# A change to a kernel

A Trainium2 kernel in Tile. Each change is traced through the code before it is run; then its result is given, and at the end why.

## The reference

~~~python
import math
import jax, jax.numpy as jnp
from jax import lax
import numpy as np
D_MODEL = 1024
BATCH = 1
SEQ = 512
DEPTH = 1
N_HEADS = 8
HEAD_DIM = 64
V_DIM = 2 * HEAD_DIM
QK_WIDTH = N_HEADS * 2 * HEAD_DIM
ATTN_WIDTH = N_HEADS * V_DIM
LRU_WIDTH = D_MODEL
LRU_BLOCKS = 8
LRU_BLOCK = LRU_WIDTH // LRU_BLOCKS
CONV_WIDTH = 4
LRU_C = 8.0
D_FF = 4 * D_MODEL
N_BUCKETS = 32
MAX_DISTANCE = 128
Q_BLOCK = 128
EPS = 1e-6
IN_WIDTH = 3 * QK_WIDTH // 2 * 0 + QK_WIDTH + QK_WIDTH + ATTN_WIDTH + 2 * LRU_WIDTH + 2 * D_MODEL
kernel_name = 'hybrid_diffattn_rglru_gated_block'
def rmsnorm(x, g):
    x32 = x.astype(jnp.float32)
    y = x32 * lax.rsqrt(jnp.mean(jnp.square(x32), axis=-1, keepdims=True) + EPS)
    return (y * g.astype(jnp.float32)).astype(x.dtype)
def rel_bucket(n):
    max_exact = N_BUCKETS // 2
    n = jnp.maximum(n, 0)
    nf = jnp.maximum(n, 1).astype(jnp.float32)
    large = max_exact + (jnp.log(nf / max_exact) / math.log(MAX_DISTANCE / max_exact)
                         * (N_BUCKETS - max_exact)).astype(jnp.int32)
    large = jnp.minimum(large, N_BUCKETS - 1)
    return jnp.where(n < max_exact, n, large)
def diff_attention(q, k, v, q_g, k_g, rel_bias, lam, subln_g, lambda_init):
    B, S = q.shape[0], q.shape[1]
    q = rmsnorm(q, q_g)
    k = rmsnorm(k, k_g)
    nb = S // Q_BLOCK
    qb = jnp.transpose(q.reshape(B, nb, Q_BLOCK, N_HEADS, 2, HEAD_DIM), (1, 0, 2, 3, 4, 5))
    k_pos = jnp.arange(S, dtype=jnp.int32)
    scale = HEAD_DIM ** -0.5
    bias_tab = rel_bias.astype(jnp.float32)
    def one_block(args):
        q_blk, blk = args
        q_pos = blk * Q_BLOCK + jnp.arange(Q_BLOCK, dtype=jnp.int32)
        rel = q_pos[:, None] - k_pos[None, :]
        bias = jnp.transpose(bias_tab[rel_bucket(rel)], (2, 0, 1))
        logits = jnp.einsum('bqhcd,bkhcd->bhcqk', q_blk, k).astype(jnp.float32) * scale
        logits = logits + bias[None, :, None]
        logits = jnp.where(rel >= 0, logits, -jnp.inf)
        p = jax.nn.softmax(logits, axis=-1)
        attn = p[:, :, 0] - lam * p[:, :, 1]
        return jnp.einsum('bhqk,bkhe->bqhe', attn.astype(v.dtype), v)
    out = lax.map(one_block, (qb, jnp.arange(nb, dtype=jnp.int32)))
    out = jnp.transpose(out, (1, 0, 2, 3, 4)).reshape(B, S, N_HEADS, V_DIM)
    out = rmsnorm(out, subln_g) * (1.0 - lambda_init)
    return out.reshape(B, S, ATTN_WIDTH)
def rg_lru_branch(xr, gr, conv_w, conv_b, w_a, b_a, w_x, b_x, lru_lambda):
    B, S, W = xr.shape
    gate = jax.nn.gelu(gr)
    xpad = jnp.pad(xr, ((0, 0), (CONV_WIDTH - 1, 0), (0, 0)))
    xc = conv_b
    for tap in range(CONV_WIDTH):
        xc = xc + xpad[:, tap:tap + S] * conv_w[tap]
    xblk = xc.reshape(B, S, LRU_BLOCKS, LRU_BLOCK)
    r = jax.nn.sigmoid(jnp.einsum('bsne,nef->bsnf', xblk, w_a) + b_a).reshape(B, S, W)
    i = jax.nn.sigmoid(jnp.einsum('bsne,nef->bsnf', xblk, w_x) + b_x).reshape(B, S, W)
    log_a = -LRU_C * r.astype(jnp.float32) * jax.nn.softplus(-lru_lambda.astype(jnp.float32))
    a = jnp.exp(log_a)
    mult = jnp.sqrt(-jnp.expm1(2.0 * log_a))
    b = mult * (i * xc).astype(jnp.float32)
    def combine(c1, c2):
        a1, b1 = c1
        a2, b2 = c2
        return a1 * a2, a2 * b1 + b2
    _, h = lax.associative_scan(combine, (a, b), axis=1)
    return (h.astype(xr.dtype)) * gate
def setup_inputs(seed: int = 0) -> dict:
    key = jax.random.key(seed)
    ks = jax.random.split(key, 24)
    f32 = jnp.float32
    nrm = lambda k, shape, scale: jax.random.normal(k, shape, f32) * scale
    gain = lambda k, shape: 1.0 + 0.05 * jax.random.normal(k, shape, f32)
    x = jax.random.normal(ks[0], (BATCH, SEQ, D_MODEL), f32)
    u = jax.random.uniform(ks[15], (DEPTH, LRU_WIDTH), f32, minval=0.9, maxval=0.999)
    a0 = u ** (1.0 / LRU_C)
    lru_lambda = jnp.log(a0) - jnp.log1p(-a0)
    return {
        'x': x,
        'norm_mix_g': gain(ks[1], (DEPTH, D_MODEL)),
        'w_in': nrm(ks[2], (DEPTH, D_MODEL, IN_WIDTH), D_MODEL ** -0.5),
        'q_norm_g': gain(ks[3], (DEPTH, HEAD_DIM)),
        'k_norm_g': gain(ks[4], (DEPTH, HEAD_DIM)),
        'lambda_q1': nrm(ks[5], (DEPTH, HEAD_DIM), 0.1),
        'lambda_k1': nrm(ks[6], (DEPTH, HEAD_DIM), 0.1),
        'lambda_q2': nrm(ks[7], (DEPTH, HEAD_DIM), 0.1),
        'lambda_k2': nrm(ks[8], (DEPTH, HEAD_DIM), 0.1),
        'subln_g': gain(ks[9], (DEPTH, V_DIM)),
        'conv_w': nrm(ks[10], (DEPTH, CONV_WIDTH, LRU_WIDTH), CONV_WIDTH ** -0.5),
        'conv_b': nrm(ks[11], (DEPTH, LRU_WIDTH), 0.02),
        'w_rg_a': nrm(ks[12], (DEPTH, LRU_BLOCKS, LRU_BLOCK, LRU_BLOCK), LRU_BLOCK ** -0.5),
        'b_rg_a': nrm(ks[13], (DEPTH, LRU_BLOCKS, LRU_BLOCK), 0.02),
        'w_rg_x': nrm(ks[14], (DEPTH, LRU_BLOCKS, LRU_BLOCK, LRU_BLOCK), LRU_BLOCK ** -0.5),
        'b_rg_x': nrm(ks[16], (DEPTH, LRU_BLOCKS, LRU_BLOCK), 0.02),
        'lru_lambda': lru_lambda,
        'w_proj_attn': nrm(ks[17], (DEPTH, ATTN_WIDTH, D_MODEL), ATTN_WIDTH ** -0.5),
        'w_proj_rnn': nrm(ks[18], (DEPTH, LRU_WIDTH, D_MODEL), LRU_WIDTH ** -0.5),
        'w_out': nrm(ks[19], (DEPTH, D_MODEL, D_MODEL), D_MODEL ** -0.5),
        'norm_mlp_g': gain(ks[20], (DEPTH, D_MODEL)),
        'w_up': nrm(ks[21], (DEPTH, D_MODEL, D_FF), D_MODEL ** -0.5),
        'w_down': nrm(ks[22], (DEPTH, D_FF, D_MODEL), D_FF ** -0.5),
        'rel_bias': nrm(ks[23], (N_BUCKETS, N_HEADS), 0.5),
    }
def reference(x, norm_mix_g, w_in, q_norm_g, k_norm_g, lambda_q1, lambda_k1, lambda_q2, lambda_k2,
              subln_g, conv_w, conv_b, w_rg_a, b_rg_a, w_rg_x, b_rg_x, lru_lambda,
              w_proj_attn, w_proj_rnn, w_out, norm_mlp_g, w_up, w_down, rel_bias):
    B, S, _ = x.shape
    offs = np.cumsum([QK_WIDTH, QK_WIDTH, ATTN_WIDTH, LRU_WIDTH, LRU_WIDTH, D_MODEL]).tolist()
    for l in range(DEPTH):
        lambda_init = 0.8 - 0.6 * math.exp(-0.3 * l)
        h = rmsnorm(x, norm_mix_g[l])
        proj = jnp.einsum('bsd,de->bse', h, w_in[l])
        q, k, v, xr, gr, g_attn, g_rnn = jnp.split(proj, offs, axis=-1)
        q = q.reshape(B, S, N_HEADS, 2, HEAD_DIM)
        k = k.reshape(B, S, N_HEADS, 2, HEAD_DIM)
        v = v.reshape(B, S, N_HEADS, V_DIM)
        lam = (jnp.exp(jnp.sum(lambda_q1[l].astype(jnp.float32) * lambda_k1[l].astype(jnp.float32)))
               - jnp.exp(jnp.sum(lambda_q2[l].astype(jnp.float32) * lambda_k2[l].astype(jnp.float32)))
               + lambda_init)
        attn_out = diff_attention(q, k, v, q_norm_g[l], k_norm_g[l], rel_bias, lam, subln_g[l], lambda_init)
        rnn_out = rg_lru_branch(xr, gr, conv_w[l], conv_b[l], w_rg_a[l], b_rg_a[l],
                                w_rg_x[l], b_rg_x[l], lru_lambda[l])
        y_attn = jnp.einsum('bse,ed->bsd', attn_out, w_proj_attn[l])
        y_rnn = jnp.einsum('bse,ed->bsd', rnn_out, w_proj_rnn[l])
        merged = jax.nn.sigmoid(g_attn) * y_attn + jax.nn.sigmoid(g_rnn) * y_rnn
        x = x + jnp.einsum('bsd,de->bse', merged, w_out[l])
        h2 = rmsnorm(x, norm_mlp_g[l])
        up = jnp.square(jax.nn.relu(jnp.einsum('bsd,df->bsf', h2, w_up[l])))
        x = x + jnp.einsum('bsf,fd->bsd', up, w_down[l])
    return x
_drawn_inputs = setup_inputs
def setup_inputs(seed=0):
    import zlib
    import numpy as np
    out = dict(_drawn_inputs(seed))
    spreads = {}
    factors = {'k_norm_g': 2.701, 'lambda_q1': 64.0, 'lambda_k2': 3.396, 'b_rg_a': 64.0, 'b_rg_x': 39.255}
    for name, (base, spread) in spreads.items():
        noise = np.random.default_rng([zlib.crc32(name.encode()), seed]).standard_normal(out[name].shape)
        drawn = base * np.exp(spread * noise) if base else spread * noise
        out[name] = __import__('jax').numpy.asarray(drawn.astype(out[name].dtype))
    for name, factor in factors.items():
        out[name] = (out[name] * factor).astype(out[name].dtype)
    return out
~~~

## The kernel

This version passes the check below. Parts that the changes do not touch are left out, as marked.

~~~python
import math
from contextlib import ExitStack
import numpy as np
import concourse.bass as bass
import concourse.tile as tile
from concourse import mybir
from concourse.masks import make_identity
from concourse._compat import with_exitstack
F32 = mybir.dt.float32
F32R = mybir.dt.float32r
I32 = mybir.dt.int32
AF = mybir.ActivationFunctionType
ALU = mybir.AluOpType
AX = mybir.AxisListType
ORDER = mybir.DependencyInfo(mybir.DependencyClass.NoSync, mybir.DependencyReason.DATA)
P = 128
S = 512
DM = 1024
NT = S // P
KT = DM // P
NH = 8
DFF = 4096
EPS = 1e-6
LAMBDA_INIT = 0.8 - 0.6 * math.exp(0.0)
NBUCKET = 32
TW = 640
MASKED = -1e30
C_CW, C_CB, C_BA, C_BX, C_LM, C_QG, C_KG, C_SG, C_G1, C_G2 = 0, 32, 40, 48, 56, 64, 65, 66, 67, 75
NSM = 83
@with_exitstack
def tile_block(ctx: ExitStack, tc: tile.TileContext, x, w_in, w_rga, w_rgx, w_pa, w_pr, w_o,
               w_up, w_dn, rel_bias, smalls, lamv, onehot, out):
    nc = tc.nc
    cp = ctx.enter_context(tc.tile_pool(name="cp", bufs=1))
    dp = ctx.enter_context(tc.tile_pool(name="dp", bufs=1, space=bass.MemoryType.DRAM))
    wp = ctx.enter_context(tc.tile_pool(name="wp", bufs=3))
    hp = ctx.enter_context(tc.tile_pool(name="hp", bufs=1))
    sm = ctx.enter_context(tc.tile_pool(name="sm", bufs=4))
    sm.tile([P, 16], F32, name="apart", bufs=1)
    es_ps = ExitStack()
    def psum_pool(name):
        es_ps.close()
        return es_ps.enter_context(tc.tile_pool(name=name, bufs=1, space=bass.MemoryType.PSUM, reuse_waits="tile"))
    pp = psum_pool("ppa")
    nb = {"acc": 3, "at": 5}
    last = {}
    class InOrder:
        def __init__(self, engine):
            self.engine = engine
        def __getattr__(self, op):
            f = getattr(self.engine, op)
            def go(*a, **k):
                ins = f(*a, **k)
                i = ins.ins if hasattr(ins, "ins") else ins
                if self.engine in last:
                    tc.add_manual_dep(i, last[self.engine], ORDER, reason="order")
                last[self.engine] = i.name
                return ins
            return go
    V, A, G, T = InOrder(nc.vector), InOrder(nc.scalar), InOrder(nc.gpsimd), nc.tensor
    def psum(tag):
        return pp.tile([P, 512], F32, tag=tag, name=tag, bufs=nb[tag])
    slots = [4]
    def weight_pair(shift, own=None):
        ts = [(own or wp).tile([P, 1024 + 64], F32R, tag=t, name=t, bufs=1 if own else 4) for t in ("whi", "wlo")]
        return [t[:, shift // 4:shift // 4 + 1024].rearrange("p (k c) -> p k c", k=4) for t in ts]
    class Weights:
        def __init__(self, ahead, raws):
            self.reqs, self.raw, self.units, self.shift = [], [], [], []
            self.pos, self.done, self.ahead, self.raws = 0, 0, ahead, raws
        def cols(self, w, c0, shift=0, k0=0, n=KT):
            for k0 in range(k0, k0 + n, 4):
                self.reqs.append((w[k0 // 4, c0 // 256], 4))
                self.shift.append(shift)
            return self
        def fetch(self):
            while len(self.raw) < min(len(self.reqs), len(self.units) + self.raws):
                src, a = self.reqs[len(self.raw)]
                raw = wp.tile([P, a, 1024 // a], F32, tag="wraw", name="wraw", bufs=2)
                nc.sync.dma_start(raw, src.rearrange("p (k c) -> p k c", k=a))
                self.raw.append(raw)
# ... lines 82 to 90 left out
            def rest():
                V.tensor_tensor(out=lo, in0=raw, in1=hi.bitcast(F32), op=ALU.subtract)
                self.raw[n] = None
                self.fetch()
# ... lines 95 to 98 left out
        def pump(self):
            if slots[0] > 0 and len(self.units) < min(len(self.reqs), self.pos + self.ahead):
                self.cast()
        def get(self):
            if len(self.units) == self.pos:
                self.cast()
            self.pos += 1
            return self.units[self.pos - 1]
        def free(self):
            slots[0] += 1
    def mm3(o, l, r, first, last):
        T.matmul(o, l[0], r[0], start=first, stop=False)
        T.matmul(o, l[0], r[1], start=False, stop=False)
        T.matmul(o, l[1], r[0], start=False, stop=last)
    def split(hi, lo, src, scale=None):
        if scale is None:
            A.copy(hi, src)
            V.tensor_tensor(out=lo, in0=src, in1=hi.bitcast(F32), op=ALU.subtract)
        else:
            A.activation(hi, src, AF.Copy, scale=scale)
            V.scalar_tensor_tensor(out=lo, in0=src, scalar=scale, in1=hi.bitcast(F32), op0=ALU.mult, op1=ALU.subtract)
# ... lines 120 to 156 left out
    def run(g):
        for _ in g:
            pass
    owed, going = [0.0], []
    def fill_in(filler, amount):
        owed[0] += amount
        while owed[0] > 0:
            got = next(filler, None)
            if got is None:
                owed[0] = 0.0
                break
            owed[0] -= got
    def chain(*gs):
        for g in gs:
            yield from g
    ident = cp.tile([P, P], F32, name="ident")
    make_identity(nc, ident)
    ones = cp.tile([P, 1], F32, name="ones")
    G.memset(ones, 1.0)
    mhalf = cp.tile([P, 16], F32, name="mhalf")
    G.memset(mhalf, -0.5)
    def rstd_of(dst, ss, n, width):
        t = sm.tile([P, width], F32, tag="ms", name="ms")
        V.tensor_scalar(out=t, in0=ss, scalar1=1.0 / n, scalar2=EPS, op0=ALU.mult, op1=ALU.add)
        G.tensor_tensor(out=dst, in0=t, in1=mhalf[:, :width], op=ALU.pow)
    class Halves:
        def __init__(self, name, skip):
            self.a = hp.tile([P, 14 * S + 16], F32R, tag="hT", name=name)[:, skip:skip + 14 * S].rearrange("p (k s) -> p k s", s=S)
            self.b = hp.tile([P, 2 * S + 48], F32R, tag="tail", name="tail")[:, :2 * S].rearrange("p (k s) -> p k s", s=S)
        def __getitem__(self, j):
            return Half(self, j)
    class Half:
        def __init__(self, both, j):
            self.both, self.j = both, j
        def __getitem__(self, at):
            k = 8 * self.j + at[1]
            return self.both.a[:, k, at[2]] if k < 14 else self.both.b[:, k - 14, at[2]]
    hT = Halves("hT", 16)
    smt = cp.tile([P, NSM], F32, name="smt")
    def h_act(k):
        return hT[0][:, k, :], hT[1][:, k, :]
    def h_tok(k, t):
        ts = slice(t * P, (t + 1) * P)
        return hT[0][:, k, ts], hT[1][:, k, ts]
    def tok_proj(bank, ws, t):
        b = bank[:, 256 * (t % 2):256 * (t % 2) + 256]
        for k in range(KT):
            w = ws[k // 4]
            mm3(b, h_tok(k, t), (w[0][:, k % 4, :], w[1][:, k % 4, :]), k == 0, k == KT - 1)
            if t == NT - 1 and k % 4 == 3:
                wa.free()
        wa.pump()
    OQ, OK_, OV, OX, OG, OGA, OGR = (j * DM for j in range(7))
# ... lines 210 to 232 left out
    stg = es_act.enter_context(tc.tile_pool(name="stg", bufs=1, side="right"))
    summed = [{p: dp.tile([P, 1024], F32, name=f"up{n}{p}") for p in ("M5", "M7", "M6", "M4")} for n in range(2, 8, 2)]
    def weight_sums(behind):
        t = stg.tile([P, 1024], F32, name="sum")
        G.tensor_copy(t[:, :1], behind[:, :1])
        for n in range(2, 8, 2):
            for blocks in (((0, None), (1, "M5"), (3, "M6"), (2, "M4")), ((1, None), (3, "M7"))):
                for b, p in blocks:
                    if p:
                        G.dma_start(t, w_up[n, b], accum_op=ALU.add)
                        G.dma_start(summed[n // 2 - 1][p], t)
                    else:
                        G.dma_start(t, w_up[n, b])
    es_act.enter_context(tc.tile_pool(name="pad", bufs=1, side="right")).tile([P, 24], F32, name="pad")
    actp = es_act.enter_context(tc.tile_pool(name="actp", bufs=16, side="right", reuse_waits="tile"))
    def unit(name, dt=F32R):
        return actp.tile([P, 2, S], dt, tag="unit", name=name)
    def gate_out(dst, j, ps, rb=None):
        u = unit("gate", F32)
        for c in range(2):
            src = ps[c]
            if rb is not None:
                src = u[:, c, :]
                V.tensor_tensor(out=src, in0=ps[c], in1=rb, op=ALU.mult)
            A.activation(u[:, c, :], src, AF.Tanh, scale=0.5)
            dst[2 * j + c] = u[:, c, :]
    with tc.tile_pool(name="p1", bufs=1) as p1:
        zero = p1.tile([P, 256], F32R, name="zero")
        V.memset(zero.bitcast(F32), 0.0)
        pw = psum("acc")
        I = InOrder(nc.tensor)
        for n in range(17):
            I.matmul(pw[:, :256], zero[:, :P], zero, start=True, stop=True)
        ssq = p1.tile([P, S], F32, name="ssq")
        xT = p1.tile([P, KT, S], F32, name="xT")
        hu = [p1.tile([P, KT, S], F32R, name=f"hu{z}", tag=f"hu{z}") for z in range(2)]
        raws = [[(wp if u else p1).tile([P, 4, 256], F32, name="wraw", tag="wraw", bufs=2) for u in range(2)] for z in range(2)]
        pieces = ((0, 1), (1, 2), (2, 4), (4, 6), (6, 8))
        def load_w(z, k0, k1):
            c0 = 256 * (k0 % 4)
            nc.sync.dma_start(raws[z][k0 // 4][:, k0 % 4:(k1 - 1) % 4 + 1, :],
                              w_in[k0 // 4, OGA // 256 + z][:, c0:c0 + 256 * (k1 - k0)].rearrange("p (k c) -> p k c", c=256))
        warm = cp.tile([P, 1], F32, name="warm")
# ... lines 276 to 285 left out
        ws = [[weight_pair(64) for u in range(2)] for z in range(2)]
        ps = [[psum("at"), psum("at")] for z in range(2)]
        for k0, k1 in pieces:
            u, kk = k0 // 4, slice(k0 % 4, (k1 - 1) % 4 + 1)
# ... lines 290 to 296 left out
            for k in range(k0, k1):
                sq = ssq if k == 0 else p1.tile([P, S], F32, tag="sq", name="sq", bufs=2)
# ... lines 299 to 301 left out
        def two(k, zs=(0, 1)):
            for z in zs:
                for c in range(2):
                    w = ws[z][k // 4]
                    cs = slice(c * P, (c + 1) * P)
                    mm3(ps[z][c], (w[0][:, k % 4, cs], w[1][:, k % 4, cs]), (hu[0][:, k, :], hu[1][:, k, :]), k == 0, k == KT - 1)
        for k in range(6):
            two(k)
        slots[0] = 2
        pr = psum("at")
        for t in range(NT):
            T.matmul(pr[:, t:t + 1], ssq[:, t * P:(t + 1) * P], ones, start=True, stop=True)
        rs = sm.tile([P, NT], F32, tag="rs4", name="rs4")
# ... lines 315 to 318 left out
        rb = p1.tile([P, S], F32, name="rb")
# ... lines 320 to 339 left out
    qg = cp.tile([P, 1], F32, name="qg")
    V.tensor_scalar(out=qg, in0=smt[:, C_QG:C_QG + 1], scalar1=0.125, scalar2=None, op0=ALU.mult)
    kg = smt[:, C_KG:C_KG + 1]
    sg = cp.tile([P, 1], F32, name="sg")
    V.tensor_scalar(out=sg, in0=smt[:, C_SG:C_SG + 1], scalar1=1.0 - LAMBDA_INIT, scalar2=None, op0=ALU.mult)
    hb = cp.tile([P, 16], F32, name="hb")
    V.tensor_scalar(out=hb, in0=smt[:, C_BA:C_BA + 16], scalar1=0.5, scalar2=None, op0=ALU.mult)
    lneg = cp.tile([P, 1], F32, name="lneg")
    sp = cp.tile([P, 2, KT], F32, name="sp")
    tdram = dp.tile([NH, TW], F32, name="tdram")
    trep = [dp.tile([1, P * TW], F32, name=f"trep{h}", tag=f"trep{h}") for h in range(NH)]
    rdram = dp.tile([NH, S], F32, name="rdram")
    es_at = ExitStack()
    wk = es_at.enter_context(tc.tile_pool(name="wk", bufs=1, reuse_waits="tile"))
    t2 = {n: wk.tile([P, 2], F32, name=n) for n in ("ls", "le")}
    t8 = [wk.tile([P, KT], F32, name=n) for n in ("ab", "e", "den", "s", "s2", "po", "tmp", "mxl")]
    wk.tile([P, 32], F32, name="apart2")
    halves = slice(0, 64), slice(64, P)
    toep = {}
    def toep_in(h):
        toep[h] = wk.tile([P, S], F32, tag="toep", name="toep", bufs=3)
        t0 = trep[h][0:1, :]
        nc.sync.dma_start(toep[h], bass.AP(tensor=t0.tensor, offset=t0.offset + 127, ap=[[TW - 1, P], [1, S]]))
    kl = [wk.tile([P, 2, S], F32R, tag=f"kl{n}", name=f"kl{n}") for n in range(3)]
# ... lines 364 to 366 left out
    PT = []
    for half in range(2):
        PT.append([wk.tile([P, 2 + 2 * half, 256], F32R, name=f"pt{half}{z}", tag=f"pt{half}{z}") for z in range(2)])
        for z in range(2):
            G.memset(PT[half][z][:, 1 + 2 * half, 0:P].bitcast(F32), 0.0)
    wk.tile([P, 16], F32, name="apart")
    def work(name):
        return wk.tile([P, S], F32, tag="pe", name=name, bufs=5)
    def bias_table():
# ... lines 376 to 381 left out
        rb = sm.tile([64, 32], F32, name="rbt", tag="rbt", bufs=1)
# ... lines 383 to 386 left out
        for (c0, n), o in zip(parts, ohs):
            ps = psum("at")
            T.matmul(ps[:32, :n], rb, o[:64, :n], start=True, stop=True)
            tb = work("tb")
# ... lines 391 to 399 left out
    def lam_diff(lt):
        lv = lt[:, :256].rearrange("p (a b c) -> p a b c", a=2, b=2)
        pv = lt[:, 256:384].rearrange("p (a c) -> p a c", a=2)
        V.tensor_tensor(out=pv, in0=lv[:, :, 0, :], in1=lv[:, :, 1, :], op=ALU.mult)
        ls, le = t2["ls"], t2["le"]
        V.tensor_reduce(out=ls, in_=pv, axis=AX.X, op=ALU.add)
        A.activation(le, ls, AF.Exp)
        V.scalar_tensor_tensor(out=lneg, in0=le[:, 1:2], scalar=-LAMBDA_INIT, in1=le[:, 0:1], op0=ALU.add, op1=ALU.subtract)
# ... lines 408 to 417 left out
        V.reciprocal(tmp, den)
        yield
        V.tensor_tensor(out=s, in0=e, in1=tmp, op=ALU.mult)
        yield
        V.tensor_tensor(out=s2, in0=s, in1=s, op=ALU.mult)
        yield
        for j in range(7, -1, -1):
            V.tensor_tensor(out=tmp, in0=po, in1=s2, op=ALU.mult)
            yield
            V.tensor_scalar(out=po, in0=tmp, scalar1=1.0 / (2 * j + 1), scalar2=None, op0=ALU.add)
            yield
        V.tensor_tensor(out=tmp, in0=po, in1=s, op=ALU.mult)
        yield
        V.scalar_tensor_tensor(out=den, in0=tmp, scalar=2.0, in1=mx, op0=ALU.mult, op1=ALU.add)
        yield
        V.tensor_scalar(out=sp[:, 0, :], in0=den, scalar1=-4.0, scalar2=None, op0=ALU.mult)
        V.tensor_scalar(out=sp[:, 1, :], in0=den, scalar1=2.0, scalar2=None, op0=ALU.mult)
        yield
    def qkv_pair(j, qk, v):
        def proj(o, bank):
            ws = [wa.get(), wa.get()]
            for t in range(NT):
                if t % 2 == 0:
                    bank.append(psum("acc"))
                tok_proj(bank[t // 2], ws, t)
                yield 2.6
        def normed_a(b, qn):
            n = wk.tile([P, S], F32, tag="qn", name="qn", bufs=4)
            A.activation(n, b, AF.Square)
            ss = sm.tile([P, 8], F32, tag="ss8", name="ss8")
            V.tensor_reduce(out=ss, in_=n.rearrange("p (g d) -> p g d", g=8), axis=AX.X, op=ALU.add)
            rs = sm.tile([P, 8], F32, tag="rs8", name="rs8")
            rstd_of(rs, ss, 64, 8)
            qn.append(n)
            return b, n, rs
        def normed_b(b, n, rs):
            V.tensor_tensor(out=n.rearrange("p (g d) -> p g d", g=8), in0=b.rearrange("p (g d) -> p g d", g=8),
                            in1=rs.rearrange("p (g o) -> p g o", o=1).broadcast_to([P, 8, 64]), op=ALU.mult)
        def turn(qi, qn, gsc, hh):
            ps = psum("at")
            for t in range(NT):
                c0 = 256 * (t % 2) + P * hh
                T.transpose(out=ps[:, t * P:(t + 1) * P], in_=qn[t // 2][:, c0:c0 + P], identity=ident)
            d = qk[hh, qi] = unit("qkT")
            def low(dst, c):
                V.scalar_tensor_tensor(out=dst, in0=ps[halves[c], :], scalar=gsc[halves[c], :], in1=d[halves[c], c, :].bitcast(F32), op0=ALU.mult, op1=ALU.subtract)
            def high(c, rows):
                A.activation(d[rows, c, :], ps[halves[c], :], AF.Copy, scale=gsc[halves[c], :])
            for c in range(2):
                high(c, halves[c])
            if qi == 0:
                for c in range(2):
                    low(d[halves[1 - c], c, :], c)
            else:
                kk = qk[hh, 2] = kl[(2 * j + hh) % 3]
                for c in range(2):
                    low(kk[halves[c], c, :], c)
                for c in range(2):
                    if j == hh == 0:
                        high(c, halves[1 - c])
                    else:
                        G.dma_start(d[halves[1 - c], c, :], d[halves[c], c, :])
        banks = {o: [] for o in (OQ, OK_, OV)}
        qn = {o: [] for o in (OQ, OK_)}
        pend, half = [], []
        for o, qi, gsc in ((OQ, 0, qg), (OK_, 1, kg), (OV, None, None)):
            for t, cost in enumerate(proj(o, banks[o])):
                half.append(None)
                ready = half.pop(0) if len(half) > 2 else None
                if ready:
                    normed_b(*ready)
                if t % 2 == 1:
                    b = banks[o][t // 2]
                    if o != OV:
                        half[-1] = normed_a(b, qn[o])
                    else:
                        vt = wk.tile([P, 2, 2, 256], F32R, tag="v", name="v", bufs=4)
                        split(vt[:, 0], vt[:, 1], b.rearrange("p (t c) -> p t c", t=2))
                        v.append(vt)
                if pend and t >= 2:
                    turn(*pend.pop(0))
                    cost += 0.45
                yield cost
                if j == 0 and o == OV and t == 0:
                    lam_diff(lt)
                if j == 0 and o != OQ:
                    next(bt)
            if o != OV:
                pend = [(qi, qn[o], gsc, 0), (qi, qn[o], gsc, 1)]
    def attention(fills, qks, vs, pads):
        st = {}
        def place(s):
            return s // NT, s % NT
        def logits(s):
            h, i = place(s)
            qk = qks[h // 2]
            qT = qk[h % 2, 0]
            N = max(256, P * (i + 1))
            lg = [psum("at"), psum("at")]
            for c in range(2):
                for z in (1, 2):
                    T.matmul(lg[c][:, :N], qT[:, c, i * P:(i + 1) * P], qk[h % 2, z][:, c, :N], start=z == 1, stop=z == 2)
            st[s] = lg
        def soft_a(s):
            h, i = place(s)
            n = P * (i + 1)
            lg = st[s]
            mx = sm.tile([P, 2], F32, tag="mx", name="mx")
            pe = [work("pe") for _ in range(2)]
            for c in range(2):
                V.tensor_tensor_reduce(out=pe[c][:, :n], in0=lg[c][:, :n], in1=toep[h][:, 384 - P * i:512], scale=1.0,
                                       scalar=-3e38, op0=ALU.add, op1=ALU.max, accum_out=mx[:, c:c + 1])
            nm = sm.tile([P, 2], F32, tag="nm", name="nm")
            V.tensor_scalar(out=nm, in0=mx, scalar1=-1.0, scalar2=None, op0=ALU.mult)
            if i == 0:
                st["sums", h] = sm.tile([P, 2, NT], F32, tag="sums", name="sums", bufs=3)
            sums = st["sums", h]
            for c in range(2):
                A.activation(pe[c][:, :n], pe[c][:, :n], AF.Exp, bias=nm[:, c:c + 1], accum_out=sums[:, c, i:i + 1])
            st[s] = pe
        def soft_b(s):
            h, i = place(s)
            n = P * (i + 1)
            pe, sums = st[s], st["sums", h]
            rc = sm.tile([P, 1], F32, tag="rc", name="rc")
            V.reciprocal(rc, sums[:, 1, i:i + 1])
            r2 = sm.tile([P, 1], F32, tag="r2", name="r2")
            V.scalar_tensor_tensor(out=r2, in0=sums[:, 0, i:i + 1], scalar=lneg, in1=rc, op0=ALU.mult, op1=ALU.mult)
            V.scalar_tensor_tensor(out=pe[0][:, :n], in0=pe[1][:, :n], scalar=r2, in1=pe[0][:, :n], op0=ALU.mult, op1=ALU.add)
            st[s] = pe[0]
        def turn(s):
            i = s % NT
            tp = psum("at")
            for b in range(i + 1):
                T.transpose(out=tp[:, b * P:(b + 1) * P], in_=st[s][:, b * P:(b + 1) * P], identity=ident)
            tv = tp[:, :P * (i + 1)].rearrange("p (b q) -> p b q", b=i + 1)
            half, qs = i // 2, slice((i % 2) * P, (i % 2) * P + P)
            pt = PT[half]
            hi, lo = (pt[z][:, :i + 1, qs] for z in range(2))
            A.copy(hi, tv)
            st["low", s] = lo, tv, hi
        def turn_low(s):
            lo, tv, hi = st["low", s]
            V.tensor_tensor(out=lo, in0=tv, in1=hi.bitcast(F32), op=ALU.subtract)
        def av(s):
            h, i = place(s)
            half = i // 2
            pt = PT[half]
            if half == 0:
                st["av", h] = psum("at")
            o = st["av", h]
            for k in range(i + 1):
                vt = vs[h // 2][k // 2]
                hh = h % 2
                mm3(o[:, 256 * half:256 * half + 256], (vt[:, 0, k % 2, P * hh:P * hh + P], vt[:, 1, k % 2, P * hh:P * hh + P]),
                    (pt[0][:, k, :], pt[1][:, k, :]), k == 0, k == i)
        def post_a(h):
            o = st["av", h]
            of = wk.tile([P, S], F32, tag="of", name="of", bufs=2)
            sq = wk.tile([P, S], F32, tag="osq", name="osq")
            A.copy(of, o)
            A.activation(sq, o, AF.Square)
            st["of", h] = of, sq
        def post_b(h):
            of, sq = st["of", h]
            ps = psum("at")
            for t in range(NT):
                T.matmul(ps[:, t:t + 1], sq[:, t * P:(t + 1) * P], ones, start=True, stop=True)
            s0 = st["sums", h][:, 0, :]
            se = sm.tile([P, NT], F32, tag="se", name="se", bufs=1)
            V.scalar_tensor_tensor(out=se, in0=s0, scalar=EPS, in1=s0, op0=ALU.mult, op1=ALU.mult)
            ms = sm.tile([P, NT], F32, tag="ms", name="ms")
            V.scalar_tensor_tensor(out=ms, in0=ps[:, :NT], scalar=1.0 / P, in1=se, op0=ALU.mult, op1=ALU.add)
            rs = sm.tile([P, NT], F32, tag="rs4", name="rs4")
            G.tensor_tensor(out=rs, in0=ms, in1=mhalf[:, :NT], op=ALU.pow)
            G.dma_start(rdram[h, :].rearrange("(p t) -> p t", p=P), rs)
        def post_c(h):
            rb_ = wk.tile([P, S], F32, tag="osq", name="rb")
            G.dma_start(rb_, rdram[h:h + 1, :].broadcast_to([P, S]))
            st["rb", h] = rb_
        def post_d(h):
            of = st["of", h][0]
            ov = of.rearrange("e (t p) -> e p t", t=NT)
            V.tensor_tensor(out=ov, in0=ov, in1=st["rb", h].rearrange("e (p t) -> e p t", t=NT), op=ALU.mult)
            aT[h] = unit("aT")
            split(aT[h][:, 0, :], aT[h][:, 1, :], of, sg)
        acts = {}
        def at(step, f, *a):
            acts.setdefault(step, []).append((f, a))
        for s in range(NH * NT):
            h, i = place(s)
            at(s, logits, s)
            at(s, soft_a, s)
            at(s + 1, soft_b, s)
            at(s + 2, turn, s)
            at(s + 2, turn_low, s)
            if i % 2 == 1:
                at(s + 3, av, s)
            if i == 3:
                at(s + 3, post_a, h)
                at(s + 4, post_b, h)
                at(s + 5, post_c, h)
                at(s + 7, post_d, h)
        for h in range(3, NH):
            at(NT * (h - 3) + 6, toep_in, h)
        order = [toep_in, post_d, post_c, post_b, av, post_a, turn, logits, soft_a, soft_b, turn_low]
        for step in sorted(acts):
            j = step // (2 * NT)
            if step >= 37:
                wb.pump()
            if step == 30:
                wa.ahead = wa.raws = 1
            if step == 36:
                wb.fetch()
            if step % (2 * NT) == 0 and j < NH // 2:
                run(fills[j])
                owed[0] = 0.0
            while step == NT * NH + 6 and going:
                next(ga)
            for f, a in sorted(acts[step], key=lambda z: order.index(z[0])):
                f(*a)
            next(bt, None)
            next(spg, None)
            if step < NT * NH + 6:
                fill_in(fills[min(j + 1, NH // 2)], pads[min(j, NH // 2)])
    def rnn_chunk(j, rp):
        def w2(name, dt=F32, bufs=2):
            return rp.tile([P, S], dt, tag=name, name=name, bufs=bufs)
        graw = rp.tile([P, 2, 2, P], F32, tag="graw", name="graw")
        for z, wsrc in enumerate((w_rga, w_rgx)):
            nc.sync.dma_start(graw[:, z], wsrc[2 * j:2 * j + 2].rearrange("n e f -> e n f"))
        gw = [rp.tile([P, 2, 2, P], F32R, tag=f"gw{z}", name=f"gw{z}") for z in range(2)]
        c1 = math.sqrt(2.0 / math.pi)
        d = [dict() for _ in range(2)]
        both = range(2)
        cw = lambda tap, c: smt[:, C_CW + 8 * tap + 2 * j + c:C_CW + 8 * tap + 2 * j + c + 1]
        def conv(px):
            def head():
                split(gw[0], gw[1], graw)
                for c in both:
                    t = 2 * j + c
                    d[c]["xc"] = w2("xc")
                    A.activation(d[c]["xc"], px[c], AF.Identity, scale=cw(3, c), bias=smt[:, C_CB + t:C_CB + t + 1])
                if j == 0:
                    weight_sums(d[0]["xc"])
            def tap(n):
                sh = 3 - n
                for c in both:
                    xc = d[c]["xc"]
                    V.scalar_tensor_tensor(out=xc[:, sh:], in0=px[c][:, :S - sh], scalar=cw(n, c), in1=xc[:, sh:], op0=ALU.mult, op1=ALU.add)
            def tail():
                for c in both:
                    d[c]["x2"] = w2("xh", F32R), w2("xl", F32R)
                    split(*d[c]["x2"], d[c]["xc"])
            return [head] + [lambda n=n: tap(n) for n in range(3)] + [tail]
        def gelu(pg):
            def a():
                for c in both:
                    d[c]["q"] = w2("q")
                    A.activation(d[c]["q"], pg[c], AF.Square)
                for c in both:
                    V.tensor_scalar(out=d[c]["q"], in0=d[c]["q"], scalar1=0.044715 * c1, scalar2=c1, op0=ALU.mult, op1=ALU.add)
            def b():
                for c in both:
                    V.tensor_tensor(out=d[c]["q"], in0=pg[c], in1=d[c]["q"], op=ALU.mult)
                for c in both:
                    A.activation(d[c]["q"], d[c]["q"], AF.Tanh)
            def e():
                for c in both:
                    V.scalar_tensor_tensor(out=d[c]["q"], in0=d[c]["q"], scalar=1.0, in1=pg[c], op0=ALU.add, op1=ALU.mult)
            return [a, b, e]
        def gates(cs):
            for c in cs:
                t = 2 * j + c
                th = []
                for z in range(2):
                    ps = psum("at")
                    mm3(ps, (gw[0][:, z, c, :], gw[1][:, z, c, :]), d[c]["x2"], True, True)
                    tt = w2(f"tt{z}")
                    A.activation(tt, ps, AF.Tanh, scale=0.5, bias=hb[:, 8 * z + t:8 * z + t + 1])
                    th.append(tt)
                d[c]["th"] = th
                ae = d[c]["ae"] = w2("ae")
                A.activation(ae, th[0], AF.Exp, scale=sp[:, 0, t:t + 1], bias=sp[:, 0, t:t + 1])
                A.activation(th[0], th[0], AF.Tanh, scale=sp[:, 1, t:t + 1], bias=sp[:, 1, t:t + 1])
        def lru():
            def a():
                for c in both:
                    w, ae = d[c]["th"][0], d[c]["ae"]
                    V.scalar_tensor_tensor(out=w, in0=ae, scalar=1.0, in1=w, op0=ALU.add, op1=ALU.mult)
            def b():
                for c in both:
                    w, ae = d[c]["th"][0], d[c]["ae"]
                    V.scalar_tensor_tensor(out=ae, in0=w, scalar=2.0, in1=w, op0=ALU.subtract, op1=ALU.mult)
                for c in both:
                    A.activation(d[c]["ae"], d[c]["ae"], AF.Sqrt, scale=-0.25)
            def e():
                for c in both:
                    V.scalar_tensor_tensor(out=d[c]["th"][1], in0=d[c]["th"][1], scalar=1.0, in1=d[c]["xc"], op0=ALU.add, op1=ALU.mult)
            def f():
                for c in both:
                    w = d[c]["th"][0]
                    A.activation(w, w, AF.Identity, scale=-1.0, bias=ones)
            def g():
                for c in both:
                    V.tensor_tensor(out=d[c]["th"][1], in0=d[c]["th"][1], in1=d[c]["ae"], op=ALU.mult)
            def h():
                for c in both:
                    V.tensor_tensor_scan(out=d[c]["ae"], data0=d[c]["th"][0], data1=d[c]["th"][1], initial=0.0, op0=ALU.mult, op1=ALU.add)
            def i():
                for c in both:
                    V.scalar_tensor_tensor(out=d[c]["q"], in0=d[c]["q"], scalar=0.5, in1=d[c]["ae"], op0=ALU.mult, op1=ALU.mult)
            def k():
                for c in both:
                    t = 2 * j + c
                    R[t] = rp.tile([P, 2, S], F32R, tag="R", name="R", bufs=8)
                    split(R[t][:, 0, :], R[t][:, 1, :], d[c]["q"])
            return [e, a, b, f, g, h, i, k]
        return conv, gelu, gates, lru
    def gate(dst, js):
        for j in js:
            yield from cols_proj(wa, h_act, lambda ps: gate_out(dst, j, ps), nb["at"] == 5)
    def y_attn():
        for j in range(4):
            def done(ps, j=j):
                for c in range(2):
                    d = tga[2 * j + c]
                    V.scalar_tensor_tensor(out=d, in0=d, scalar=1.0, in1=ps[c], op0=ALU.add, op1=ALU.mult)
            yield from cols_proj(wa, lambda k: (aT[k][:, 0, :], aT[k][:, 1, :]), done)
    def y_rnn(mh):
        act = lambda k: (R[k][:, 0, :], R[k][:, 1, :])
        firsts = []
        for j in range(4):
            def done(ps, j=j):
                for c in range(2):
                    t = 2 * j + c
                    m = tgr[t]
                    V.scalar_tensor_tensor(out=m, in0=m, scalar=1.0, in1=ps[c], op0=ALU.add, op1=ALU.mult)
                    V.tensor_tensor(out=m, in0=m, in1=tga[t], op=ALU.add)
                    mT[t] = mh[0][:, t, :], mh[1][:, t, :]
                    split(mT[t][0], mT[t][1], m, 0.5)
            if j < 2:
                firsts.append(done)
            else:
                yield from cols_proj(wb, act, done)
            if j == 1:
                ps = [[psum("acc"), psum("acc")] for _ in firsts]
                for u in range(2):
                    for b, f in zip(ps, firsts):
                        hi, lo = wb.get()
                        for k in range(4):
                            for c in range(2):
                                cs = slice(c * P, (c + 1) * P)
                                mm3(b[c], (hi[:, k, cs], lo[:, k, cs]), act(4 * u + k), u == k == 0, u == 1 and k == 3)
                            if k == 3:
                                wb.free()
                                if u == 1:
                                    f(b)
                            wb.pump()
                            yield 1.3
    ga = chain(gate(tga, [3]), gate(tgr, range(4)))
    bt = bias_table()
    next(bt)
    lt = work("lt")
    nc.sync.dma_start(lt[:, :256].rearrange("p (a b c) -> p a b c", a=2, b=2),
                      lamv.rearrange("(o a b c) -> o a b c", o=1, a=2, b=2).broadcast_to([P, 2, 2, 64]))
    spg = softplus()
    qks, vs = [{} for _ in range(4)], [[] for _ in range(4)]
    attention([qkv_pair(j, qks[j], vs[j]) for j in range(4)] + [ga], qks, vs, [3.6] * 4 + [2.8])
    while going:
        next(ga)
    wb.pump()
    es_at.close()
    pp = psum_pool("ppb")
    nb = {"acc": 6, "at": 2}
    with tc.tile_pool(name="rp", bufs=1, reuse_waits="tile") as rp:
        fill = chain(ga, y_attn())
        side = []
        spare = [0]
        def tick(cost):
            fill_in(fill, cost * 0.35)
            if len(wa.units) == len(wa.reqs):
                wb.ahead = wb.raws = 2
                wb.pump()
            spare[0] += 1
            while side and spare[0] > 0:
                spare[0] -= 1
                side.pop(0)()
            spare[0] = min(spare[0], 1)
        keep = []
        pend = None
        for j in range(4):
            conv, gelu, gates, lru = rnn_chunk(j, rp)
            for n, cost in enumerate(cols_proj(wb, h_act, keep.append)):
                if pend and n == 2:
                    pend[0]((0,))
                if pend and n == 4:
                    pend[0]((1,))
                    side.extend(pend[1]())
                    pend = None
                tick(cost)
            side[:0] = conv(keep.pop())
# ... lines 820 to 838 left out
    fin = ctx.enter_context(tc.tile_pool(name="fin", bufs=1, reuse_waits="tile"))
    h2 = fin.tile([P, 16 * 1024 + 64], F32R, name="h2")
    onesr = h2[:, :1]
    h2 = h2[:, 48:48 + 16 * 1024].rearrange("p (r i f s) -> p r i f s", r=2, i=4, f=8)
    x2 = fin.tile([P, KT, S], F32, name="x2")
    for k in range(0, KT, 2):
        nc.sync.dma_start(x2[:, k:k + 2, :], x[:, k * S:(k + 2) * S].rearrange("p (k s) -> p k s", s=S))
    r2 = fin.tile([P, S], F32, name="r2")
    scratch = fin.tile([P, 4, S], F32, tag="us1", name="scratch")
# ... lines 848 to 850 left out
    def hi_part(dst, src):
        A.copy(dst[:, 0], src)
    def lo_part(dst, src):
        V.tensor_tensor(out=dst[:, 1], in0=src, in1=dst[:, 0].bitcast(F32), op=ALU.subtract)
    def sums_to(fs, a21, a11, a22, a12):
        for m, (x, y, op) in enumerate(((a21, a22, ALU.subtract), (fs[:, 0], a11, ALU.subtract), (a11, a21, ALU.subtract), (a12, fs[:, 1], ALU.add))):
            V.tensor_tensor(out=fs[:, m], in0=x, in1=y, op=op)
    def merged(j):
        def done(ps):
            q = fin.tile([P, 4, 256], F32, tag="q", name="q")
# ... lines 861 to 868 left out
            def sums():
                fs = fin.tile([P, 4, 256], F32, tag="fs", name="fs")
                sums_to(fs, *(q[:, m] for m in (1, 0, 3, 2)))
                hi_part(d[:, :, 4:8], fs)
                late.append(lambda: lo_part(d[:, :, 4:8], fs))
            def squares():
                for c in range(2):
                    t = 2 * j + c
                    sq = ssq if t == 0 else scratch[:, 2 + t % 2, :]
                    A.activation(sq, x2[:, t, :], AF.Square)
                    if t:
                        late.append(lambda sq=sq: V.tensor_tensor(out=ssq, in0=ssq, in1=sq, op=ALU.add))
            owing.extend((squares, sums) if j == 3 else (sums, squares))
        return cols_proj(wb, lambda k: mT[k], done)
    FORM = {"M1": 0, "M4": 1, "M2": 2, "M5": 3, "M6": 4, "M7": 5, "M3": 6}
# ... lines 884 to 886 left out
    def products(kind, a, order=ORDER7, first=3, lead=()):
        steps.extend((kind, a, p, q) for q in (range(first), range(first, 4)) for p in lead)
        steps.extend((kind, a, p, every) for p in order if p not in lead)
    I = InOrder(nc.tensor)
# ... lines 891 to 914 left out
    def load():
        while n_load[0] < min(len(loads), n_free[0] + 4):
            n = n_load[0]
            if n >= 2 and len(wb.raw) < len(wb.reqs):
                break
            what, src = loads[n]
            t = fin.tile([P, 4, 256], F32, tag="rx", name="raw", bufs=2) if n % 4 < 2 else wp.tile([P, 4, 256], F32, tag="wraw", name="raw", bufs=2)
            nc.sync.dma_start(t, src.rearrange("p (k c) -> p k c", k=4))
            raw[what] = t
            n_load[0] += 1
    def drop(what):
        dead.add(what)
        while n_free[0] < n_load[0] and loads[n_free[0]][0] in dead:
            n_free[0] += 1
        load()
    def can_cast():
        load()
        n = len(units)
        if n == len(ops) or slots[0] == 0:
            return False
        kind, a, p = ops[n]
        return all((kind, a, q) in raw for q in (uses[p] if kind == "dn" else (p,)))
    added, cast = set(), set()
    def plus(n):
        if n in added or n >= len(ops):
            return
        kind, a, p = ops[n]
        if kind == "dn" and p in ("M5", "M6"):
            x, y = (raw.get((kind, a, q)) for q in uses[p])
            if x is None or y is None:
                return
            V.tensor_tensor(out=x, in0=x, in1=y, op=ALU.add)
        added.add(n)
    def cast_hi():
        n = len(units)
        plus(n)
        slots[0] -= 1
        kind, a, p = ops[n]
        src = raw[kind, a, uses[p][0] if kind == "dn" else p]
        own = n % 5 == 4
        hi, lo = weight_pair((0 if own else 64) if kind != "pl" else 192 if own else 0, fin if own else None)
        A.copy(hi, src)
        units.append((hi, lo))
        half.append((hi, lo, src, ops[n]))
# ... lines 959 to 975 left out
    def ahead():
        if half:
            cast_lo()
        if can_cast():
            cast_hi()
    finished, freed = set(), [0]
    def finish(o):
        finished.add(o)
        while freed[0] < len(ops) and ops[freed[0]] in finished:
            freed[0] += 1
            slots[0] += 1
    clk, due = [0.0], []
    def later(us, f):
        due.append((clk[0] + us, f))
    def tick(us):
        clk[0] += us
        for d in sorted(due, key=lambda d: d[0]):
            if d[0] <= clk[0]:
                due.remove(d)
                d[1]()
    two = lambda b: b.rearrange("p (u s) -> p u s", u=2)
    forms, quads = [None] * 8, {}
    def begin(n):
        if n % 2:
            t = fin.tile([P, 7168 + 64], F32R, tag="us1", name="us")[:, 48:48 + 7168]
        else:
            t = hp.tile([P, 7168], F32R, tag="hT", name="us")
        forms[n] = t.rearrange("p (r f h s) -> p r f h s", r=2, f=7, h=2)
    def squared(q, a, b, src=None):
        A.activation(q[:, a:b], q[:, a:b] if src is None else src, AF.Relu)
        A.activation(q[:, a:b], q[:, a:b], AF.Square)
    def part(n, which, f0, f1, src, u=slice(0, 2)):
        return lambda: which(forms[n][:, :, f0:f1, u], src)
    def total(n, fs, *ms, u=slice(0, 2)):
        q = quads[n][0][:, :, u]
        fs = [f[:, :, u] for f in fs]
        for m in ms:
            x, y, op = ((q[:, 0], q[:, 2], ALU.subtract), (fs[0][:, 0], q[:, 1], ALU.subtract), (q[:, 1], q[:, 0], ALU.subtract), (q[:, 3], fs[0][:, 1], ALU.add))[m]
            V.tensor_tensor(out=fs[m // 2][:, m % 2], in0=x, in1=y, op=op)
    def rests():
        return hp.tile([P, 2, 2, 256], F32, tag="tail", name="fs"), fin.tile([P, 2, 2, 256], F32, tag="fs", name="fs")
    def up_out(n, p, X, Y, Z):
        if p == "M1":
            begin(n)
            snap = fin.tile([P, 2, 256], F32, tag="fs", name="snap")
            A.copy(snap, two(Y))
            quads[n] = fin.tile([P, 4, 2, 256], F32, tag="q", name="q"), snap
# ... lines 1023 to 1049 left out
    def plain_out(n, c, u, ps):
        odd = n % 2
        if c == u == 0:
            begin(n)
            quads[n] = fin.tile([P, 4, 2, 256], F32, tag="q", name="q"), None
# ... lines 1055 to 1100 left out
                    def scaled(o=o, t=t, u=u, s=s):
                        V.tensor_tensor(out=o, in0=o, in1=r2[:, s].rearrange("p (o s) -> p o s", o=1).broadcast_to([P, u.stop - u.start, 256]), op=ALU.mult)
                        nc.sync.dma_start(out[(t + u.start) * P:(t + u.stop) * P, s].rearrange("(u p) s -> p u s", p=P), o)
                    later(9.0, scaled) if m == 0 else scaled()
    s2 = hp.tile([P, 2, S], F32R, tag="tail", name="s2")
    def sums2():
        split(s2[:, 0], s2[:, 1], ssq)
    def norm2():
        ps = psum("acc")
        for z in range(2):
            I.matmul(ps, onesr.broadcast_to([P, P]), s2[:, z], start=z == 0, stop=z == 1)
        V.tensor_scalar(out=r2, in0=ps, scalar1=1.0 / DM, scalar2=EPS, op0=ALU.mult, op1=ALU.add)
        for t in range(KT):
            later(1.0 + 2.2 * t, lambda t=t: V.tensor_tensor(out=x2[:, t, :], in0=x2[:, t, :], in1=r2, op=ALU.mult))
        later(66.0, lambda: V.reciprocal(r2, r2))
# ... lines 1116 to 1137 left out
    for n, (kind, a, p, pairs) in enumerate(steps):
# ... lines 1139 to 1167 left out
        X, Y, Z = banks[kind, a]
# ... lines 1169 to 1197 left out
def _onehot():
    d = 511 - np.arange(TW)
    n = np.maximum(d, 0)
    nf = np.maximum(n, 1).astype(np.float32)
    large = 16 + (np.log(nf / np.float32(16)) / np.float32(math.log(8.0)) * np.float32(16)).astype(np.int32)
    b = np.where(n < 16, n, np.minimum(large, NBUCKET - 1))
    oh = np.zeros((64, TW), np.float32)
    for y in range(TW):
        oh[b[y] if d[y] >= 0 else NBUCKET, y] = 1.0
    return oh
def kernel(**inputs):
# ... lines 1209 to 1212 left out
    smalls = np.concatenate([
        pt(g["conv_w"][0]), pt(g["conv_b"]), pt(g["b_rg_a"].reshape(1, DM)), pt(g["b_rg_x"].reshape(1, DM)), pt(g["lru_lambda"]),
        np.tile(g["q_norm_g"][0], 2).reshape(P, 1), np.tile(g["k_norm_g"][0], 2).reshape(P, 1), g["subln_g"][0].reshape(P, 1), pt(g["norm_mix_g"]), pt(g["norm_mlp_g"])], axis=1)
# ... lines 1216 to 1224 left out
    for name, a in ins.items():
        a = np.ascontiguousarray(a)
        arrays[f"in_{name}_dram"] = a
        args.append(nc.dram_tensor(f"in_{name}_dram", a.shape, mybir.dt.from_np(a.dtype), kind="ExternalInput").ap())
    args.append(nc.dram_tensor("out_0_dram", (DM, S), F32, kind="ExternalOutput").ap())
# ... lines 1230 to 1234 left out
~~~

## The check

Each version is built for the chip and then run in the instruction-level simulator with its race detector on. The run must end, and the outputs must be finite and agree with the reference within bounds. A version can fail by a data race, a semaphore race, a deadlock, NaN or inf, wrong values, a read of memory that it has not written, or a refusal by the build. The simulator fills memory that was never written with NaN and refuses most reads of bytes that still belong to an earlier tile. Tile gives a tile its slot at its first write; tiles of one tag take their slots in the order in which the code first writes them, while other ready work may be reordered; a deadlock over slots is found when the kernel is built.

## Change 1, to the kernel above

~~~diff
--- before.py
+++ after.py
@@ -615,7 +615,7 @@
                 at(s + 3, av, s)
             if i == 3:
                 at(s + 3, post_a, h)
-                at(s + 4, post_b, h)
+                at(s + 5, post_b, h)
                 at(s + 5, post_c, h)
                 at(s + 7, post_d, h)
         for h in range(3, NH):
~~~

### Trace

1. The diff has one hunk, in the scheduling loop of `attention`: `at(s + 4, post_b, h)` becomes `at(s + 5, post_b, h)`. The places touched are `post_b`'s PSUM tile of tag `at` (5 slots), its read of `sq` (tag `osq`), its read of `sums`, the small tiles `se`, `ms` and `rs4`, and its write of DRAM row `rdram[h]`. No shape or operand changes.

2. Steps by hand. `post_*` is registered only when `i == 3`, so s = 4h+3.
   - h=0 (s=3): `post_a` at 6, `post_b` at 8 (was 7), `post_c` at 8, `post_d` at 10.
   - h=3 (s=15): 18, 20, 20, 22.
   - h=7 (s=31): 34, 36, 36, 38.

   `post_b` and `post_c` of one head now always share a step.

3. Which comes first within the shared step? They are registered as `post_b`, then `post_c`, but execution uses `sorted(acts[step], key=lambda z: order.index(z[0]))`. With `order = [toep_in, post_d, post_c, post_b, av, ...]`, `post_c` has index 2 and `post_b` index 3. Stable sorting preserves registration order only for equal keys, and these keys differ. So at step 8 `post_c(0)` is issued before `post_b(0)`, and the same holds for every head.

4. Could `sums` be lost by the delay? `st["sums", h]` has `bufs=3`. Head 0's tile is first written at step 0, head 1's at step 4, head 2's at step 8 and head 3's at step 12. `post_b(0)` reads at step 8, before head 3 needs the slot. The `st` keys are per head, so the Python lookup is also right. This closes.

5. Could the single `osq` buffer deadlock? `post_a` writes `sq` in it. `post_c` makes `rb_` with the same tag and fills it by DMA. `post_b`'s four matmuls, which read `sq`, now come after that DMA in code. The DMA must wait until `sq` is released, hence for those matmuls.
   - They run on `T = nc.tensor`, outside the `InOrder` wrapper, and need `sq`, `ones` and an `at` slot.
   - The preceding `at` tiles come from earlier steps' logits, turns and av, plus projections. Their printed readers are V and A instructions already in the code before this point, and none of those needs `rb_`.
   - The G instructions of `post_b` (`pow`, then the store) stand behind the `rb_` DMA on G, but the matmuls do not need them.

   The printed lines show no cycle over `osq`.

6. Who writes `rdram[h]` before `post_c` reads it? `rdram = dp.tile([NH, S], F32, name="rdram")` only declares it. The sole printed writer is `G.dma_start(rdram[h, :]..., rs)` in `post_b`. The reader is `G.dma_start(rb_, rdram[h:h + 1, :].broadcast_to([P, S]))` in `post_c`. At step 8 for h=0 no row has been written, so the read precedes the tile's very first write. For h=3 at step 20, rows 0 to 2 hold data and row 3 does not. Each row is stored once, so no older value lies in it.

7. Can the scheduler swap the two DMAs back? Both go through `G`, whose wrapper adds `tc.add_manual_dep(i, last[self.engine], ORDER, ...)`, fixing the load before the store. The tracked dependency between them is now a write after a read, which points the same way. The load therefore has no producer to wait for. The accesses are ordered, only in the wrong order, so this is not a race.

8. What follows from the read? `post_d(0)` at step 10 multiplies `of` by `st["rb", h]`, then `split` forms `aT[0]`, which `y_attn` consumes. If the load were let through, 2048 bytes of never-written DRAM would be spread over 128 partitions as NaN and reach every output through the attention projection. The unwritten read is upstream of any NaN arithmetic.

9. The remaining neighbour: step 36 has `post_c(7)`, `post_b(7)`, and `wb.fetch()` issued before them. The fetch uses weight tiles and sync loads, so it does not supply row 7 either. `of` with `bufs=2` sees no change, since `post_b` does not read it. The omitted part of `cols_proj` is not needed for the verdict.

10. Weighing: the misordered load happens for all eight heads on every schedule, beginning at step 8. It reads a DRAM tile with no earlier write, before any multiplication can spread NaN. The build might also object by another route, even through a cycle on G, but the underlying fault remains the read before the write. The forecast is failure by a read of unwritten memory, with NaN as the next likeliest description.

Verdict before the run: it reads memory that it has not written, or goes out of bounds (chance of passing: 2 in 100).

### Result

The version produced NaN or inf.

~~~text
NonfiniteError: rdram_471 has 65536 nan elements, 100%
~~~

## Trying a fix

Steps 3 and 6 found it: `rdram_471` is `rdram`, loaded by `post_c` before `post_b` stores the row. The message's 65536 elements are the `[P, S]` broadcast, 128 times 512, all NaN. A repair can issue `post_b` first within their shared step.

~~~diff
--- before.py
+++ after.py
@@ -621,5 +621,5 @@
         for h in range(3, NH):
             at(NT * (h - 3) + 6, toep_in, h)
-        order = [toep_in, post_d, post_c, post_b, av, post_a, turn, logits, soft_a, soft_b, turn_low]
+        order = [toep_in, post_d, post_b, post_c, av, post_a, turn, logits, soft_a, soft_b, turn_low]
         for step in sorted(acts):
             j = step // (2 * NT)
~~~

Each row is stored before its load, and `sq` is read before `rb_` takes the `osq` slot; `post_d` still comes two steps later. Before the change, `post_b` and `post_c` never shared a step, so the swap reorders nothing else. The new risk is that step 35 is now empty: one `fill_in` drops out, which shifts projections and weight slots near the pool switch. The `going` loops likely absorb that. The `at` bank of `post_b` precedes that of `av`, so the five banks should suffice. Chance of passing: 88 in 100.

The patched version passed the check.

The run confirms that putting `post_b` ahead of `post_c` in `order` cures the fault and that the empty step 35 does no harm here; it was not run on a chip. The change is kept whole. Given up is the one-step gap between store and load. The step at which `post_c` is registered is another place to mend. That the `going` loops absorb the lost `fill_in` rests on the left-out `cols_proj`.

## Why change 1 failed

Tile tracks dependencies in the order in which the code issues the instructions, so a load issued before the store of its row does not wait for that store. Before the change, `at(s + 4, post_b, h)` kept the store one step ahead, whatever `order` said. A chip would be harmed too (not run): `post_d` would scale by whatever the DRAM held, since the row is stored only afterwards.

The trace in hindsight. The cause was reached, but the kind of failure named first was not the one reported. Steps 3 and 6 decided it, and both hold.

Step 10 missed in its forecast, "failure by a read of unwritten memory, with NaN as the next likeliest description": the check stopped on NaN elements. Its doubt that the build might object is settled, since the failing version was built and simulated; that also settles, for a build, the slot question over `osq` in step 5. The step numbers for heads 0, 3 and 7 and the 2048 bytes of step 8 recount correctly. Step 5 looked only at printed readers of `at` tiles, with parts of `bias_table` and the whole definition of `cols_proj` left out. Step 9 did not note that step 35 had become empty; the patched version leaves it so and passed.

To carry over. When a change moves one stage of a software schedule into the same step as its consumer, check the tie-breaking order within a step. A read traced before the write that should feed it gets no wait for that write, whether the data passes through DRAM or through an on-chip tile.
